# A change to a kernel

A Trainium2 kernel in raw Bass. Each change is traced through the code before it is run; then its result is given, and at the end why.

## The inputs

From the reference program:

~~~python
D_MODEL = 1024
BATCH = 1
SEQ = 1024
DEPTH = 1
DEC_BATCH = 8
DEC_SEQ = 1
PAST_LEN = 2048
PAGE_SIZE = 128
HEAD_DIM = 64
DIL_GROUPS = ((128, 1), (512, 4), (2048, 16))
N_GROUPS = 3
HEADS_PER_GROUP = 4
N_DIL_HEADS = N_GROUPS * HEADS_PER_GROUP
DIL_WIDTH = N_DIL_HEADS * HEAD_DIM
DIL_OUT = HEADS_PER_GROUP * HEAD_DIM
BLOCK = 128
POOL_WINDOWS = (2, 4, 8, 16)
POOL_GROUP = 128
POOL_WIDTH = POOL_GROUP * len(POOL_WINDOWS)
POOL_STATE = max(POOL_WINDOWS) - 1
MEM_LEN = 256
MEM_HEADS = 4
MEM_HEAD_DIM = 128
MEM_WIDTH = MEM_HEADS * MEM_HEAD_DIM
N_BUCKETS = 32
MAX_DISTANCE = 2048
D_FF = 2816
N_BRANCH = 3
IN_COLS = 3 * DIL_WIDTH + POOL_WIDTH + MEM_WIDTH + N_BRANCH * D_MODEL
EPS = 1e-6
NEG_INF = -1e30
kernel_name = "hybrid_dilated_pool_memory_decoder_step"
_drawn_inputs = setup_inputs
def setup_inputs(seed: int = 0) -> dict:
    key = jax.random.key(seed)
    ks = iter(jax.random.split(key, 40))
    f32 = jnp.float32
    def nrm(shape, scale):
        return jax.random.normal(next(ks), shape, f32) * scale
    def gain(shape):
        return 1.0 + nrm(shape, 0.1)
    D = D_MODEL
    inp = {}
    inp["x_prompt"] = nrm((BATCH, SEQ, D), 1.0)
    inp["x_sample"] = nrm((DEC_BATCH, DEC_SEQ, D), 1.0)
    for g, (win, dil) in enumerate(DIL_GROUPS):
        inp["cache_win%d_kv" % g] = nrm((DEPTH, DEC_BATCH, min(win, PAST_LEN), 2, HEADS_PER_GROUP, HEAD_DIM), 1.0)
    inp["state_pool"] = nrm((DEPTH, DEC_BATCH, POOL_STATE, POOL_WIDTH), 1.0)
    inp["cache_mem_kv"] = nrm((DEPTH, DEC_BATCH, MEM_LEN, 2, MEM_HEADS, MEM_HEAD_DIM), 1.0)
    inp["mem_prompt"] = nrm((BATCH, MEM_LEN, D), 1.0)
    inp["rel_bias"] = nrm((N_BUCKETS, N_DIL_HEADS), 0.5)
    inp["g_ffn1"] = gain((DEPTH, D))
    inp["w1_gate"] = nrm((DEPTH, D, D_FF), D ** -0.5)
    inp["w1_up"] = nrm((DEPTH, D, D_FF), D ** -0.5)
    inp["w1_down"] = nrm((DEPTH, D_FF, D), D_FF ** -0.5)
    inp["g_mix"] = gain((DEPTH, D))
    inp["w_in"] = nrm((DEPTH, D, IN_COLS), D ** -0.5)
    inp["w_pool"] = nrm((DEPTH, len(POOL_WINDOWS), POOL_GROUP, POOL_GROUP), POOL_GROUP ** -0.5)
    inp["pool_scale"] = gain((DEPTH, POOL_WIDTH))
    inp["g_mem"] = gain((DEPTH, D))
    inp["w_mem_kv"] = nrm((DEPTH, D, 2 * MEM_WIDTH), D ** -0.5)
    inp["w_oa"] = nrm((DEPTH, DIL_OUT, D), DIL_OUT ** -0.5)
    inp["w_ob"] = nrm((DEPTH, POOL_WIDTH, D), POOL_WIDTH ** -0.5)
    inp["w_oc"] = nrm((DEPTH, MEM_WIDTH, D), MEM_WIDTH ** -0.5)
    inp["w_out"] = nrm((DEPTH, D, D), D ** -0.5)
    inp["g_ffn2"] = gain((DEPTH, D))
    inp["w2_gate"] = nrm((DEPTH, D, D_FF), D ** -0.5)
    inp["w2_up"] = nrm((DEPTH, D, D_FF), D ** -0.5)
    inp["w2_down"] = nrm((DEPTH, D_FF, D), D_FF ** -0.5)
    inp["g_final"] = gain((D,))
    return inp
def setup_inputs(seed=0):
    import zlib
    import numpy as np
    out = dict(_drawn_inputs(seed))
    spreads = {}
    factors = {}
    for name, (base, spread) in spreads.items():
        noise = np.random.default_rng([zlib.crc32(name.encode()), seed]).standard_normal(out[name].shape)
        drawn = base * np.exp(spread * noise) if base else spread * noise
        out[name] = __import__('jax').numpy.asarray(drawn.astype(out[name].dtype))
    for name, factor in factors.items():
        out[name] = (out[name] * factor).astype(out[name].dtype)
    return out
~~~

## The kernel

This version passes the check below. Parts that the changes do not touch are left out, as marked.

~~~python
from contextlib import ExitStack
import numpy as np
import concourse.bass as bass
from concourse import mybir
F32 = mybir.dt.float32
F32R = mybir.dt.float32r
ALU = mybir.AluOpType
ACT = mybir.ActivationFunctionType
AX_X = mybir.AxisListType.X
P = 128
D = 1024
SEQ = 1024
NS = 8
T = SEQ + NS
KD = D // P
CHUNKS = ((0, 352), (352, 352), (704, 328))
NCH = len(CHUNKS)
CH = CHUNKS[0][1]
TB = SEQ // P
# ... lines 20 to 25 left out
    def __init__(self, eng, sem, base=0):
        self.eng, self.sem, self.base, self.n = eng, sem, base, 0
# ... lines 28 to 36 left out
class Stage:
    def __init__(self, nc, name):
        self.nc, self.name, self.ctx = nc, name, ExitStack()
    def __enter__(self):
        return self
    def __exit__(self, *e):
        return self.ctx.__exit__(*e)
    def sbuf(self, name, shape, dt=F32):
        return self.ctx.enter_context(self.nc.sbuf_tensor(f"{self.name}_{name}", shape, dt))
    def sem(self, name):
        sem = self.nc.alloc_semaphore(f"{self.name}_{name}")
        SEMS.append(sem)
        return sem
    def block(self):
        return self.ctx.enter_context(self.nc.Block())
# ... lines 52 to 56 left out
    def __init__(self, nc, ctx):
        self.raw = ctx.enter_context(nc.sbuf_tensor("stream_raw", [P, KD, 2 * P], F32))
        self.high, self.low = ([ctx.enter_context(nc.sbuf_tensor(f"stream_{part}{t}", [P, KD, P], F32R))
                                for t in range(2)] for part in ("high", "low"))
        self.arrived = nc.alloc_semaphore("stream_arrived")
        self.rounded = nc.alloc_semaphore("stream_rounded")
        self.split = nc.alloc_semaphore("stream_split")
        self.base = 0
    def load(self, sp, n, w, col, i=None):
        if not isinstance(n, int) or n > 0:
            sp.wait_ge(self.split, 2 * n)
        first = col if i is None else col(i)
        sp.dma_start(self.raw[:, :, :], w[:, :, bass.ds(first, 2 * P)]).then_inc(self.arrived, 16)
# ... lines 70 to 82 left out
    def __init__(self, st, m, which):
        self.m, self.which = m, which
        self.high = st.sem("part_high")
        self.low = st.sem("part_low")
# ... lines 87 to 104 left out
        rows = st.sbuf("table", [NG * HG, NG, 384])
# ... lines 106 to 111 left out
        turned = st.sem("turned")
# ... lines 113 to 122 left out
        m.bias_stored = st.sem("stored")
        block = st.block()
# ... lines 125 to 262 left out
    def __init__(self, parts, parts_from, norm=None, roots_from=NCH):
        self.parts, self.parts_from, self.norm, self.roots_from = parts, parts_from, norm, roots_from
    def tensor(self, pe, c):
        if c >= self.parts_from:
            pe.wait_ge(self.parts.low, (c + 1) * KD)
        if self.norm and c == NCH - 1:
            pe.wait_ge(self.norm.rooted, NCH)
    def scalar(self, act):
        for c in range(self.parts_from, NCH):
            for k in range(KD):
                self.parts.scalar_high(act, k, c)
        for c in range(self.roots_from, NCH):
            self.norm.scalar_root(act, c)
    def vector(self, dve):
        for c in range(self.parts_from, NCH):
            for k in range(KD):
                self.parts.vector_low(dve, KD * c + k + 1, k, c)
    def vector_inverts(self, dve, chunks):
        for c in chunks:
            if c >= self.roots_from:
                self.norm.vector_invert(dve, c)
                dve.wait_ge(self.norm.inverted, c + 1)
class Norm:
    def __init__(self, st, m, which, banks):
        self.m, self.banks = m, banks
        self.parts = Parts(st, m, which)
        self.sq = st.sbuf("sq", [P, 2, CH])
        self.ssum = st.sbuf("ssum", [P, T])
        self.squared = st.sem("squared")
        self.summed = st.sem("summed")
        self.meaned = st.sem("meaned")
        self.rooted = st.sem("rooted")
        self.inverted = st.sem("inverted")
# ... lines 296 to 307 left out
        if self.banks[c] in self.banks[:c]:
# ... lines 309 to 326 left out
def ffn(nc, m, name, w_gate, w_up, w_down, rest, next_norm, then):
    with Stage(nc, name) as st:
# ... lines 329 to 352 left out
        block = st.block()
# ... lines 354 to 445 left out
        def _(dve):
# ... lines 447 to 463 left out
            def pair(i, more, start=False):
                order = Count(dve, own, i * (3 * GU_UNITS))
                for n in range(GU_UNITS):
                    t, c = divmod(n, NCH)
                    gate, hid, by = silu[:, n % 2, width(c)], up[:, width(c)], m.rstd[:, chunk(c)]
# ... lines 469 to 510 left out
            def _(gp):
                norm.pool_clear(gp)
                for n in range(LATE):
                    norm.add(gp, n, n % 2, n // KD)
        stream.base += PAIRS
    return Rest(norm.parts, NCH - 1, norm, 1) if norm else None
def final(nc, m, g_final, y_prompt, y_sample):
    BLOCKS = TB + 1
    with Stage(nc, "final") as st:
# ... lines 520 to 524 left out
        turned = st.sem("turned")
# ... lines 526 to 531 left out
        block = st.block()
        yp = y_prompt.rearrange("a (b p) d -> p (a b) d", p=P)
        def rows(b):
# ... lines 535 to 538 left out
        def _(pe):
            for b in range(BLOCKS):
                if b >= 4:
                    pe.wait_ge(normed, b - 3)
                for k in range(KD):
                    last = pe.transpose(m.ps[rows(b), 2 * (b % 4) + k // 4, (k % 4) * P:(k % 4 + 1) * P],
                                        m.x[:, k, b * P:min((b + 1) * P, T)], m.ident[:, :])
                last.then_inc(turned, 1)
        @block.scalar
        def _(act):
            def square(b):
# ... lines 550 to 552 left out
                act.activation(junk[rows(b), b % 2, :], flat(b), ACT.Square,
                               accum_out=stat[rows(b), 0, b:b + 1]).then_inc(squared, 1)
# ... lines 555 to 561 left out
        def _(dve):
            dve.wait_ge(gain_in, 16)
            def shift(b):
                dve.wait_ge(squared, b + 1)
                dve.tensor_scalar(stat[rows(b), 1, b:b + 1], stat[rows(b), 0, b:b + 1], 1.0 / D, EPS, ALU.mult,
                                  ALU.add).then_inc(shifted, 1)
            shift(0)
            for b in range(BLOCKS):
# ... lines 570 to 572 left out
                dve.reciprocal(stat[rows(b), 2, b:b + 1], stat[rows(b), 1, b:b + 1]).then_inc(inverted, 1)
                dve.wait_ge(inverted, b + 1)
                dve.scalar_tensor_tensor(tok[rows(b), b, :], flat(b), stat[rows(b), 2, b:b + 1], gain[rows(b), :],
                                         ALU.mult, ALU.mult).then_inc(normed, 1)
        @block.sync
        def _(sp):
            sp.dma_start(gain[:, :], g_final.partition_broadcast(P)).then_inc(gain_in, 16)
            for b in range(TB):
                sp.wait_ge(normed, b + 1)
                sp.dma_start(yp[:, b, :], tok[:, b, :]).then_inc(out_done, 16)
            sp.wait_ge(normed, BLOCKS)
            sp.dma_start(y_sample.rearrange("n a d -> (n a) d"), tok[0:NS, TB, :]).then_inc(out_done, 16)
            sp.wait_ge(out_done, 16 * BLOCKS)
GROUPS = ((128, 1), (512, 4), (2048, 16))
NG = len(GROUPS)
HG = 4
DH = 64
GW = HG * DH
QKV = NG * GW
NPOOL = 4
POOL_W = NPOOL * P
MH = 4
MEM = 256
MEM_W = MH * P
Z_COL = 3 * QKV
QM_COL = Z_COL + POOL_W
GATE_COL = QM_COL + MEM_W
NEG = -1e30
REACH = 128
RES = GW + 2 * HG
class Product:
    def __init__(self, st, m, w, cols, pairs, then, banks=2 * NCH):
        self.banks = banks
        self.m, self.w, self.cols, self.pairs, self.then = m, w, cols, pairs, then
        self.base = m.stream.base
        self.done = st.sem("product_done")
# ... lines 609 to 618 stand in the diff
                rest.tensor(pe, c)
            pe.wait_ge(self.taken, i * (2 * NCH) + (n + 1))
            for k in range(KD):
                if ready is not None and t == 0:
                    pe.wait_ge(ready, c * KD + (k + 1))
                last = product(pe, self.m.ps[:, n % self.banks, width(c)], stream.high[t][:, k, :], stream.low[t][:, k, :],
                               self.m.uh[:, k, chunk(c)], self.m.ul[:, k, chunk(c)], k == 0, k == KD - 1)
            last.then_inc(self.done, 1)
            if after is not None:
                after(n)
    def tensor(self, pe, rest=None):
        with pe.Fori(0, self.pairs) as i:
            self.tensor_pair(pe, i, rest=rest)
    def scalar_next(self, act, i, t):
        act.wait_ge(self.done, i * (2 * NCH) + (t + 1) * NCH)
        self.m.stream.split_high(act, self.base + i + 1, t)
    def scalar(self, act):
        with act.Fori(0, self.pairs) as i:
            for t in range(2):
# ... lines 638 to 646 stand in the diff
                self.m.stream.split_low(dve, self.base + i + 1, t)
            if after is not None:
                after(n)
    def vector(self, dve, take, rest=None):
        self.vector_start(dve)
        if rest is not None:
            rest.vector(dve)
# ... lines 654 to 662 stand in the diff
    def close(self):
        self.m.stream.base += self.pairs
def scaled(dve, m, c, out, src):
    return dve.tensor_tensor(out, src, m.rstd[:, chunk(c)], ALU.mult)
# ... lines 667 to 722 stand in the diff
        falling = logit[:, 1, :, :]
        prob = st.sbuf("prob", [P, 2, HG, 2 * P])
        turned = st.sbuf("turned", [P, 2, 2, HG, P])
        neg = st.sbuf("neg", [P, 2, HG])
        res = st.sbuf("res", [P, TB, RES])
        bias_in = st.sem("bias_in")
        bias_ready = st.sem("bias_ready")
        kv_turned = st.sem("kv_turned")
        kv_taken_dve = st.sem("kv_taken_dve")
        kv_taken_act = st.sem("kv_taken_act")
        scored = st.sem("scored")
        logits = st.sem("logits")
        maxed = st.sem("maxed")
        negated = st.sem("negated")
        exped = st.sem("exped")
        p_turned = st.sem("p_turned")
        p_taken_act = st.sem("p_taken_act")
        p_taken_dve = st.sem("p_taken_dve")
        weighed = st.sem("weighed")
        res_taken = st.sem("res_taken")
        stored = st.sem("stored")
        block = st.block()
# ... lines 745 to 756 stand in the diff
                sp.dma_start(falling[:, i, :], tile).then_inc(bias_in, 16)
            n_out = 0
            for b in range(TB):
                for part in range(max(1, P // length)):
                    rows = min(P, length)
                    r, l0 = divmod(b * P + part * rows, length)
                    t_first = l0 * dil + r
                    if t_first >= SEQ - kept or g == 2:
                        n_out += 1
                        if part == 0:
                            sp.wait_ge(kv_taken_act if b % 2 else kv_taken_dve, b // 2 + 1)
                        l_out = l0 - (SEQ - kept) // dil
                        dst = kv_out.rearrange("(l r) c -> r l c", r=dil)[r, l_out:l_out + rows, :]
                        sp.dma_start(dst, kv[part * rows:(part + 1) * rows, b, :]).then_inc(stored, 16)
            for b in range(TB):
                sp.wait_ge(res_taken, b + 1)
                for part in range(max(1, P // length)):
                    rows = min(P, length)
                    r, l0 = divmod(b * P + part * rows, length)
                    dst = m.group_out.rearrange("(l r) g c -> r l g c", r=dil)[r, l0:l0 + rows, g, :]
                    m.res_out += 1
                    sp.dma_start(dst, res[part * rows:(part + 1) * rows, b, :]).then_inc(m.res_stored, 16)
            sp.wait_ge(stored, 16 * n_out)
        @block.tensor
        def _(pe):
            def scores(b):
                if b >= 2:
                    pe.wait_ge(logits, b - 1)
                for i, h in enumerate(head_at):
                    rows = slice(DH * (h % 2), DH * (h % 2) + DH)
# ... lines 787 to 791 left out
                last.then_inc(scored, 1)
            def turn(b):
                pe.wait_ge(exped, HG * (b + 1))
                if b > 0:
                    pe.wait_ge(p_taken_act, b)
                    pe.wait_ge(p_taken_dve, b)
                for kb in range(0 if blocks[b][1] else 1, 2):
                    for i in range(HG):
                        last = pe.transpose(m.ps[:, 4 + kb, i * P:(i + 1) * P], prob[:, b % 2, i, kb * P:(kb + 1) * P],
                                            m.ident[:, :])
                last.then_inc(p_turned, 1)
            def weigh(b):
                pe.wait_ge(p_taken_act, b + 1)
                pe.wait_ge(p_taken_dve, b + 1)
# ... lines 806 to 808 left out
                if b >= 2:
                    pe.wait_ge(res_taken, b - 1)
                for i, h in enumerate(head_at):
                    first = 0 if blocks[b][1] else 1
# ... lines 813 to 816 left out
                last.then_inc(weighed, 1)
            scores(0)
            scores(1)
            for b in range(TB):
                if b >= 2:
                    pe.wait_ge(kv_taken_act if b % 2 else kv_taken_dve, b // 2)
                for i in range(4):
                    last = pe.transpose(m.ps[:, 6 + b % 2, i * P:(i + 1) * P], qkv[:, 2 + i, b * P:(b + 1) * P],
                                        m.ident[:, :])
                last.then_inc(kv_turned, 1)
            for b in range(TB):
                turn(b)
                if b + 2 < TB:
                    scores(b + 2)
                weigh(b)
        @block.scalar
        def _(act):
            def exps(b):
                act.wait_ge(negated, b + 1)
                if b >= 2:
                    act.wait_ge(p_turned, b - 1)
                w = seen(b)
# ... lines 839 to 846 stand in the diff
            exps(0)
            for b in range(TB):
                act.wait_ge(p_turned, b + 1)
                if b >= 2:
                    act.wait_ge(weighed, b - 1)
                act.activation(turned[:, b % 2, 1, :, :], m.ps[:, 5, :].rearrange("p (i q) -> p i q", i=HG),
                               ACT.Copy).then_inc(p_taken_act, 1)
                if b + 1 < TB:
                    exps(b + 1)
        @block.vector
        def _(dve):
            dve.wait_ge(bias_in, 16 * HG)
            dve.tensor_copy(bias[:, :, :], falling[:, :, ::-1]).then_inc(bias_ready, 1)
            dve.wait_ge(bias_ready, 1)
            if length < P:
                dve.memset(bias[length:P, :, P:P + length], NEG).then_inc(bias_ready, 1)
                dve.wait_ge(bias_ready, 2)
            def soft(b):
                w = seen(b)
                dve.wait_ge(scored, b + 1)
                if b >= 2:
                    dve.wait_ge(exped, HG * (b - 1))
                src = m.ps[:, 2 * (b % 2):2 * (b % 2) + 2, :].rearrange("p a (i k) -> p (a i) k", k=2 * P)
                dve.scalar_tensor_tensor(logit[:, b % 2, :, w], src[:, :, w], DH ** -0.5, bias[:, :, w], ALU.mult,
                                         ALU.add).then_inc(logits, 1)
                dve.wait_ge(logits, b + 1)
                dve.tensor_reduce(res[:, b, GW + HG:GW + 2 * HG], logit[:, b % 2, :, w], AX_X,
                                  ALU.max).then_inc(maxed, 1)
# ... lines 875 to 882 stand in the diff
            copy_kv(0)
            soft(0)
            for b in range(2, TB, 2):
                copy_kv(b)
            for b in range(TB):
                if b + 1 < TB:
                    soft(b + 1)
                dve.wait_ge(p_turned, b + 1)
                if b >= 2:
                    dve.wait_ge(weighed, b - 1)
                if blocks[b][1]:
                    dve.tensor_copy(turned[:, b % 2, 0, :, :], m.ps[:, 4, :].rearrange("p (i q) -> p i q", i=HG)
                                    ).then_inc(p_taken_dve, 1)
                else:
                    dve.sem_inc(p_taken_dve, 1)
                if b >= 1:
                    dve.wait_ge(weighed, b)
                    dve.tensor_copy(res[:, b - 1, 0:GW], m.ps[:, 6 + (b - 1) % 2, 0:GW]).then_inc(res_taken, 1)
            dve.wait_ge(weighed, TB)
            dve.tensor_copy(res[:, TB - 1, 0:GW], m.ps[:, 6 + (TB - 1) % 2, 0:GW]).then_inc(res_taken, 1)
class MemoryKeys:
    MT = MEM // P
    def __init__(self, st, nc, m, mem_prompt, w_mem_kv, new_mem_kv):
        self.nc, self.m, self.mem_prompt = nc, m, mem_prompt
        self.out = new_mem_kv.rearrange("a n (t p) c h e -> p (a n t) (c h e)", p=P)
        self.w_v = w_mem_kv.rearrange("a (k p) f -> p (a k) f", p=P)
        self.kv = st.sbuf("kv", [P, self.MT, 2 * MEM_W])
# ... lines 910 to 921 left out
        self.turned = st.sem("turned_sem")
# ... lines 923 to 941 left out
    def scalar(self, act, proj):
        act.wait_ge(self.tok_in, 16)
        for t in range(self.MT):
            act.activation(self.turned_m[:, 4 * t:4 * t + 4, :].rearrange("p a f -> p (a f)"), self.tok[:, t, :], ACT.Square,
                           accum_out=self.stat[:, 0, t:t + 1]).then_inc(self.squared, 1)
# ... lines 947 to 1006 left out
def merge(nc, m, name, branch, first, w_in, w_o, bh, bl, kt, then, late, side_job=None):
    with Stage(nc, name) as st:
# ... lines 1009 to 1012 left out
        side = side_job(st) if side_job else None
# ... lines 1014 to 1025 left out
        block = st.block()
        units = 2 * NCH
        pairs = KD // 2
# ... lines 1029 to 1158 left out
            def _(gp):
                side.gpsimd(gp)
# ... lines 1161 to 1163 left out
        pairs = KD // 2
        proj = Product(st, m, w_out, lambda i: i * (2 * P), pairs, then)
# ... lines 1166 to 1168 left out
        block = st.block()
# ... lines 1170 to 1173 left out
        def _(sp):
            proj.load(sp)
        @block.tensor
        def _(pe):
            def mean(n):
                if n > NCH:
                    norm.tensor_mean(pe, n - NCH - 1, (pairs - 1) * units + n)
            proj.tensor_pair(pe, 0, ready=mix_low)
            with pe.Fori(1, pairs - 1) as i:
                proj.tensor_pair(pe, i)
            proj.tensor_pair(pe, pairs - 1, after=mean)
            norm.tensor_mean(pe, NCH - 1, pairs * units)
# ... lines 1186 to 1228 left out
        def _(gp):
            norm.pool_clear(gp)
            with gp.Fori(0, pairs) as i:
                for n in range(units):
                    norm.add(gp, i * units + n, n % 2, n % NCH)
# ... lines 1234 to 1237 left out
PAD = 16
def pool_values(nc, m, z, w_in, then, caches, new_kv):
    rows = NS * HG
    with Stage(nc, "samp") as st:
        proj = Product(st, m, w_in, lambda i: i * (2 * P) + Z_COL, NPOOL // 2, then, banks=NCH)
# ... lines 1243 to 1249 left out
        prob = st.sbuf("prob", [rows, NG, REACH + 1])
# ... lines 1251 to 1264 left out
        scored = st.sem("scored")
        own = st.sem("own")
        logits = st.sem("logits")
        new_scored = st.sem("new_scored")
        rowed = st.sem("rowed")
        maxed = st.sem("maxed")
        exped = st.sem("exped")
# ... lines 1272 to 1274 left out
        weighed = st.sem("weighed")
        block = st.block()
        flat = prob[:, :, :].rearrange("p g r -> p (g r)")
        def take(dve, i, t, c, src):
            out = z[:, i * 2 + t, PAD + CHUNKS[c][0]:PAD + CHUNKS[c][0] + CHUNKS[c][1]]
            return scaled(dve, m, c, out, src)
# ... lines 1281 to 1420 left out
        def _(act):
            for t in range(2):
                proj.scalar_next(act, 0, t)
            proj.scalar_next(act, 1, 0)
            act.wait_ge(maxed, 1)
            act.activation(flat, flat, ACT.Exp, bias=small[:, 1:2], accum_out=small[:, 2:3]).then_inc(exped, 1)
            proj.scalar_next(act, 1, 1)
# ... lines 1428 to 1431 left out
        proj = Product(st, m, w_in, lambda i: i * (2 * P) + QM_COL, MH // 2, then, banks=NCH)
# ... lines 1433 to 1436 left out
        first = st.sbuf("first", [P, PAD])
# ... lines 1438 to 1441 left out
        top = st.sbuf("top", [P, TB, HG])
# ... lines 1443 to 1448 left out
        turned = st.sem("turned")
# ... lines 1450 to 1452 left out
        ready = st.sem("ready")
# ... lines 1454 to 1456 left out
        exped = st.sem("exped")
# ... lines 1458 to 1461 left out
        block = st.block()
        maxima = [part[:, :, g, GW + HG:RES] for g in range(NG)]
        def take(dve, i, t, c, src):
            return scaled(dve, m, c, q[:, i * 2 + t, chunk(c)], src)
# ... lines 1466 to 1484 left out
        def _(sp):
            proj.load(sp)
# ... lines 1487 to 1610 left out
def memory_attention(nc, m, q, kt, kt_in):
    MT = MEM // P
    scale = P ** -0.5
    with Stage(nc, "mematt") as st:
        v = st.sbuf("v", [P, MT, MEM_W])
        v_in = st.sem("v_in")
        prob = st.sbuf("prob", [P, 2, MH, MEM])
        turned_p = st.sbuf("turned_p", [P, 2, MT, MH, P])
        stat = st.sbuf("stat", [P, 2, 4, MH])
        scored = st.sem("scored")
        own = st.sem("own")
        negated = st.sem("negated")
        exped = st.sem("exped")
        normal = st.sem("normal")
        p_turned = st.sem("p_turned")
        p_taken_act = st.sem("p_taken_act")
        p_taken_dve = st.sem("p_taken_dve")
        weighed = st.sem("weighed")
        res_taken = st.sem("res_taken")
        stored = st.sem("stored")
        block = st.block()
        @block.sync
        def _(sp):
            sp.dma_start(v[:, :, :], m.mem_v).then_inc(v_in, 16)
            for b in range(TB):
                sp.wait_ge(res_taken, b + 1)
                sp.dma_start(m.mem_out[:, :, b * P:(b + 1) * P], q[:, :, b * P:(b + 1) * P]).then_inc(stored, 16)
            sp.wait_ge(stored, 16 * TB)
        @block.tensor
        def _(pe):
            def scores(b):
                if b >= 2:
                    pe.wait_ge(exped, MH * (b - 1))
                for h in range(MH):
                    last = pe.matmul(m.ps[:, 2 * (b % 2) + h // 2, (h % 2) * MEM:(h % 2 + 1) * MEM],
                                     q[:, h, b * P:(b + 1) * P], kt[:, h, :], start=True, stop=True)
                last.then_inc(scored, 1)
            def turn(b):
                pe.wait_ge(normal, b + 1)
                if b >= 1:
                    pe.wait_ge(p_taken_act, b)
                    pe.wait_ge(p_taken_dve, b)
                for t in range(MT):
                    for h in range(MH):
                        last = pe.transpose(m.ps[:, 4 + t, h * P:(h + 1) * P], prob[:, b % 2, h, t * P:(t + 1) * P],
                                            m.ident[:, :])
                last.then_inc(p_turned, 1)
# ... lines 1658 to 1678 left out
        def _(act):
            def exps(b):
# ... lines 1681 to 1683 left out
                for h in range(MH):
                    act.activation(prob[:, b % 2, h, :], m.ps[:, 2 * (b % 2) + h // 2, (h % 2) * MEM:(h % 2 + 1) * MEM],
                                   ACT.Exp, bias=stat[:, b % 2, 1, h:h + 1], scale=scale,
                                   accum_out=stat[:, b % 2, 2, h:h + 1]).then_inc(exped, 1)
# ... lines 1688 to 1704 left out
        def _(dve):
            order = Count(dve, own)
            def top(b):
# ... lines 1708 to 1710 left out
                src = m.ps[:, 2 * (b % 2):2 * (b % 2) + 2, :].rearrange("p a (i k) -> p (a i) k", k=MEM)
# ... lines 1712 to 1728 left out
class SampleMemory:
    MT = MEM // P
    ROWS = NS * MH
    def __init__(self, st, m, cache):
        self.m, self.scale = m, P ** -0.5
        self.c_v = cache.rearrange("a n (t p) c h e -> p (a n) t c (h e)", p=P)
        self.keys = st.sbuf("keys", [P, 2, self.MT, MEM_W])
# ... lines 1736 to 1738 left out
        self.prob = st.sbuf("prob", [self.ROWS, self.MT, P])
# ... lines 1740 to 1748 left out
        self.scored = st.sem("key_scored")
        self.rowed = st.sem("rowed")
        self.own = st.sem("side_own")
        self.maxed = st.sem("maxed")
        self.exped = st.sem("exped")
# ... lines 1754 to 1756 left out
        self.weighed = st.sem("weighed")
    U_TOK, U_SPREAD, U_ROWS, U_COLS, U_WEIGH = 0, 2, 20, 26, 28
    def gpsimd(self, gp):
        for n in range(NS):
            if n >= 2:
                gp.wait_ge(self.scored, n - 1)
            gp.dma_start(self.keys[:, n % 2, :, :], self.c_v[:, n, :, 0, :]).then_inc(self.key_in[n % 2], 16)
        for n in range(NS):
            if n >= 2:
                gp.wait_ge(self.weighed, n - 1)
            gp.dma_start(self.vals[:, n % 2, :, :], self.c_v[:, n, :, 1, :]).then_inc(self.val_in[n % 2], 16)
# ... lines 1768 to 1804 left out
    def vector(self, dve, u):
# ... lines 1806 to 1810 left out
        if off == 0 and 0 <= n < NS:
            dve.wait_ge(self.spread, n + 1)
            dve.wait_ge(self.key_in[n % 2], 16 * (n // 2 + 1))
            keys = self.keys[:, n % 2, :, :]
# ... lines 1815 to 1837 left out
    def scalar(self, act):
        act.wait_ge(self.maxed, 1)
        act.activation(self.flat, self.flat, ACT.Exp, bias=self.small[:, 1:2], scale=self.scale,
                       accum_out=self.small[:, 2:3]).then_inc(self.exped, 1)
class Memory:
    pass
def decoder_step(nc, i, o):
    SEMS.clear()
    m = Memory()
    with ExitStack() as ctx:
        def sb(name, shape, dt=F32):
            return ctx.enter_context(nc.sbuf_tensor(name, shape, dt))
# ... lines 1850 to 1852 left out
        m.rstd = sb("rstd", [P, T])
        m.ident = sb("ident", [P, P])
# ... lines 1855 to 1859 left out
        m.s_qkv = sb("s_qkv", [P, 6 * NG, NS])
# ... lines 1861 to 1865 left out
        m.ps = ctx.enter_context(nc.psum_tensor("ps", [P, 8, 512], F32))
        m.bias_rows = nc.dram_tensor("bias_rows", (NG, NG * HG, 384), F32).ap()
        m.group_out = nc.dram_tensor("group_out", (SEQ, NG, RES), F32).ap()
        m.att_out = nc.dram_tensor("att_out", (P, 2, SEQ), F32).ap()
        m.pool_out = nc.dram_tensor("pool_out", (P, NPOOL, SEQ), F32).ap()
        m.mem_kt = nc.dram_tensor("mem_kt", (P, MH, MEM), F32).ap()
        m.mem_v = nc.dram_tensor("mem_v", (P, MEM // P, MEM_W), F32).ap()
        m.mem_out = nc.dram_tensor("mem_out", (P, MH, SEQ), F32).ap()
        m.new_scores = nc.dram_tensor("new_scores", (NS, HG, NG), F32).ap()
        m.own_in, m.inv_in = i["const_own"], i["const_inv"]
        gains = [i[n] for n in ("g_ffn1", "g_mix", "g_mem", "g_ffn2", "g_final")]
        w_in = i["w_in"].rearrange("a (k p) f -> p (a k) f", p=P)
        w_out = i["w_out"].rearrange("a (k p) f -> p (a k) f", p=P)
        w_o = [i[n].rearrange("a (k p) f -> p (a k) f", p=P) for n in ("w_oa", "w_ob", "w_oc")]
        def gates(branch):
            return w_in, GATE_COL + branch * D
        w_gate1, w_gate2 = (i[n].rearrange("a (k p) f -> p (a k) f", p=P) for n in ("w1_gate", "w2_gate"))
        rest = load_tokens(nc, m, i, gains, (w_gate1, 0))
# ... lines 1884 to 1893 stand in the diff
                            [o[f"new_win{g}_kv_sample"] for g in range(NG)])
                clear_semaphores(nc)
                q = queries.sbuf("q", [P, MH, T])
                kt = queries.sbuf("kt", [P, MH, MEM])
                kt_in = queries.sem("kt_in")
                memory_queries(nc, m, q, z, w_in, gates(1), kt, kt_in, i["state_pool"], i["w_pool"], o["new_pool_prompt"],
                               o["new_pool_sample"])
            memory_attention(nc, m, q, kt, kt_in)
        with nc.sbuf_tensor("mix", [P, KD, T], F32, side="right") as mix:
            m.mix = mix
            for branch, name, kt, then, late, job in (
# ... lines 1905 to 1907 left out
                with Stage(nc, f"branch_{name}") as st:
                    high, low = (st.sbuf(n, [P, kt, T], F32R) for n in ("high", "low"))
                    merge(nc, m, f"merge_{name}", branch, branch == 1, w_in, w_o[branch], high, low, kt, then, late, job)
            rest = mix_out(nc, m, w_out, G_FFN2, (w_gate2, 0))
# ... lines 1912 to 1922 left out
    for g, (_, dil) in enumerate(GROUPS):
# ... lines 1924 to 1950 left out
~~~

## The check

Each version is built for the chip and then run in the instruction-level simulator with its race detector on. The run must end, and the outputs must be finite and agree with the reference within bounds. A version can fail by a data race, a semaphore race, a deadlock, NaN or inf, wrong values, a read of memory that it has not written, or a refusal by the build. The simulator fills memory that was never written with NaN and refuses most reads of bytes that still belong to an earlier tile.

## Change 1, to the kernel above

~~~diff
--- before.py
+++ after.py
@@ -609,10 +609,12 @@
         self.taken = st.sem("product_taken")
     def load(self, sp):
         self.m.stream.load_all(sp, self.pairs, self.w, self.cols, self.then)
-    def tensor_pair(self, pe, i, ready=None, after=None, rest=None):
+    def tensor_pair(self, pe, i, ready=None, after=None, rest=None, before=None):
         stream = self.m.stream
         for n in range(2 * NCH):
             t, c = divmod(n, NCH)
+            if before is not None:
+                before(n)
             if c == 0:
                 pe.wait_ge(stream.split, (self.base + i) * 2 + (t + 1))
             if rest is not None:
@@ -638,9 +640,11 @@
                 self.scalar_next(act, i, t)
     def vector_start(self, dve):
         dve.sem_inc(self.taken, self.banks)
-    def vector_pair(self, dve, i, take, after=None):
+    def vector_pair(self, dve, i, take, after=None, before=None):
         for n in range(2 * NCH):
             t, c = divmod(n, NCH)
+            if before is not None:
+                before(n)
             dve.wait_ge(self.done, i * (2 * NCH) + (n + 1))
             take(dve, i, t, c, self.m.ps[:, n % self.banks, width(c)]).then_inc(self.taken, 1)
             if c == NCH - 1:
@@ -654,9 +658,22 @@
             rest.vector_inverts(dve, range(NCH))
         with dve.Fori(0, self.pairs) as i:
             self.vector_pair(dve, i, take)
-    def tensor_beside(self, pe, beside):
+    def tensor_with(self, pe, side, rest=None):
         for i in range(self.pairs):
-            self.tensor_pair(pe, i, after=lambda n: beside(i * (2 * NCH) + n))
+            self.tensor_pair(pe, i, rest=rest, before=lambda n: side.tensor(pe, i * (2 * NCH) + n))
+    def scalar_with(self, act, side):
+        for i in range(self.pairs):
+            for t in range(2):
+                for c in range(NCH):
+                    side.scalar(act, i * (2 * NCH) + t * NCH + c)
+                self.scalar_next(act, i, t)
+    def vector_with(self, dve, take, side):
+        self.vector_start(dve)
+        for i in range(self.pairs):
+            self.vector_pair(dve, i, take, before=lambda n: side.vector(dve, i * (2 * NCH) + n))
+    def tensor_beside(self, pe, beside, rest=None):
+        for i in range(self.pairs):
+            self.tensor_pair(pe, i, after=lambda n: beside(i * (2 * NCH) + n), rest=rest)
     def vector_beside(self, dve, take, beside):
         for i in range(self.pairs):
             self.vector_pair(dve, i, take, after=lambda n: beside(i * (2 * NCH) + n))
@@ -667,56 +684,240 @@
 def blocks_of(g):
     in_residue = SEQ // GROUPS[g][1] // P
     return [(b, in_residue > 1 and b % in_residue != 0) for b in range(TB)]
-def attention(nc, m, g, w_in, new_kv, then, side_job=None, rest=None):
+def project(nc, m, g, w_in, qkv, then, side_job=None, beside_job=None, rest=None):
+    dil = GROUPS[g][1]
+    with Stage(nc, f"qkv{g}") as st:
+        side = side_job(st) if side_job else None
+        beside = beside_job(st) if beside_job else None
+        proj = Product(st, m, w_in, lambda i: i * QKV + g * GW, 3, then, banks=NCH if side or beside else 2 * NCH)
+        block = st.block()
+        def take(dve, i, t, c, src):
+            n_l = (min(CHUNKS[c][0] + CHUNKS[c][1], SEQ) - CHUNKS[c][0]) // dil
+            l0 = CHUNKS[c][0] // dil
+            if c == NCH - 1:
+                at = i * (2 * NG) + (2 * g + t)
+                dve.tensor_tensor(m.s_qkv[:, bass.ds(at, 1), :], src[:, SEQ - CHUNKS[c][0]:].unsqueeze(1),
+                                  m.rstd[:, SEQ:T].unsqueeze(1), ALU.mult)
+            out = qkv[:, bass.ds(i * 2 + t, 1), 0:SEQ].rearrange("p a (r l) -> p (a r) l", r=dil)[:, :, l0:l0 + n_l]
+            by = m.rstd[:, CHUNKS[c][0]:CHUNKS[c][0] + n_l * dil]
+            return dve.tensor_tensor(out, src[:, 0:n_l * dil].rearrange("p (l r) -> p r l", r=dil),
+                                     by.rearrange("p (l r) -> p r l", r=dil), ALU.mult)
+        @block.sync
+        def _(sp):
+            proj.load(sp)
+        @block.tensor
+        def _(pe):
+            if side:
+                proj.tensor_with(pe, side, rest)
+            else:
+                proj.tensor_beside(pe, lambda u: beside.tensor(pe, u), rest)
+        @block.scalar
+        def _(act):
+            if rest:
+                rest.scalar(act)
+            if side:
+                proj.scalar_with(act, side)
+            else:
+                beside.scalar(act, proj)
+        @block.vector
+        def _(dve):
+            if side:
+                proj.vector_with(dve, take, side)
+            else:
+                proj.vector_start(dve)
+                if rest is not None:
+                    rest.vector(dve)
+                    rest.vector_inverts(dve, range(NCH))
+                proj.vector_beside(dve, take, lambda u: beside.vector(dve, u))
+        @block.gpsimd
+        def _(gp):
+            (side or beside).gpsimd(gp)
+        proj.close()
+class Attention:
+    RING = 3
+    def __init__(self, st, nc, m, g, qkv, new_kv):
+        self.nc, self.m, self.g, self.qkv = nc, m, g, qkv
+        self.dil = GROUPS[g][1]
+        self.length = SEQ // self.dil
+        self.blocks = blocks_of(g)
+        self.kv_out = new_kv.rearrange("a n t c h d -> (a n t) (c h d)")
+        self.kv = st.sbuf("kv", [P, self.RING, 2 * GW])
+        self.bias = st.sbuf("bias", [P, HG, 2 * P])
+        self.logit = st.sbuf("logit", [P, HG, 2 * P])
+        self.prob = st.sbuf("prob", [P, HG, 2 * P])
+        self.turned = st.sbuf("turned", [P, 2, HG, P])
+        self.neg = st.sbuf("neg", [P, HG])
+        self.res = st.sbuf("res", [P, 2, RES])
+        self.bias_in = st.sem("bias_in")
+        self.bias_ready = st.sem("bias_ready")
+        self.kv_turned = st.sem("kv_turned")
+        self.kv_taken = st.sem("kv_taken")
+        self.scored = st.sem("scored")
+        self.logits = st.sem("logits")
+        self.maxed = st.sem("maxed")
+        self.negated = st.sem("negated")
+        self.exped = st.sem("exped")
+        self.p_turned = st.sem("p_turned")
+        self.p_taken_act = st.sem("p_taken_act")
+        self.p_taken_dve = st.sem("p_taken_dve")
+        self.weighed = st.sem("weighed")
+        self.res_taken = st.sem("res_taken")
+        self.kv_stored = [st.sem(f"kv_stored{i}") for i in range(self.RING)]
+        self.res_stored = [st.sem(f"res_stored{i}") for i in range(2)]
+        kept = SEQ - self.kv_out.shape[0]
+        self.keeps = [self.first_token(b) >= kept for b in range(TB)]
+    head_at = [2 * (i % 2) + i // 2 for i in range(HG)]
+    def first_token(self, b):
+        r, l0 = divmod(b * P, self.length)
+        return l0 * self.dil + r
+    def seen(self, b):
+        return slice(0 if self.blocks[b][1] else P, 2 * P)
+    def rows_of(self, dram, b, first):
+        r, l0 = divmod(b * P, self.length)
+        return dram.rearrange("(l r) c -> r l c", r=self.dil)[r, l0 - first:l0 - first + P, :]
+    def gpsimd(self, gp):
+        for i, h in enumerate(self.head_at):
+            row = self.m.bias_rows[self.g, self.g * HG + h, :]
+            gp.dma_start(self.logit[:, i, :], bass.AP(row.tensor, row.offset, [[1, P], [1, 2 * P]])
+                         ).then_inc(self.bias_in, 16)
+        kept = SEQ - self.kv_out.shape[0]
+        group_out = self.m.group_out[:, self.g, :]
+        for b in range(TB):
+            if self.keeps[b]:
+                gp.wait_ge(self.kv_taken, b + 1)
+                gp.dma_start(self.rows_of(self.kv_out, b, kept // self.dil), self.kv[:, b % self.RING, :]
+                             ).then_inc(self.kv_stored[b % self.RING], 16)
+            if b >= 1:
+                self.store_result(gp, group_out, b - 1)
+        self.store_result(gp, group_out, TB - 1)
+        for i in range(self.RING):
+            n = sum(self.keeps[i::self.RING])
+            if n:
+                gp.wait_ge(self.kv_stored[i], 16 * n)
+        for i in range(2):
+            gp.wait_ge(self.res_stored[i], 16 * (TB // 2))
+    def store_result(self, gp, group_out, b):
+        gp.wait_ge(self.res_taken, b + 1)
+        gp.dma_start(self.rows_of(group_out, b, 0), self.res[:, b % 2, :]).then_inc(self.res_stored[b % 2], 16)
+    def turn_keys(self, pe, b):
+        if b >= 2:
+            pe.wait_ge(self.res_taken, b - 1)
+        for i in range(4):
+            last = pe.transpose(self.m.ps[:, 7, i * P:(i + 1) * P], self.qkv[:, 2 + i, b * P:(b + 1) * P],
+                                self.m.ident[:, :])
+        last.then_inc(self.kv_turned, 1)
+    def scores(self, pe, b):
+        if b >= 1:
+            pe.wait_ge(self.logits, b)
+        w = self.seen(b)
+        for i, h in enumerate(self.head_at):
+            rows = slice(DH * (h % 2), DH * (h % 2) + DH)
+            last = pe.matmul(self.m.ps[:, 3 + i // 2, (i % 2) * 2 * P + w.start:(i % 2 + 1) * 2 * P],
+                             self.qkv[rows, h // 2, b * P:(b + 1) * P],
+                             self.qkv[rows, 2 + h // 2, (b - 1) * P + w.start:(b + 1) * P], start=True, stop=True)
+        last.then_inc(self.scored, 1)
+    def turn(self, pe, b):
+        pe.wait_ge(self.exped, HG * (b + 1))
+        if b >= 1:
+            pe.wait_ge(self.p_taken_act, b)
+            pe.wait_ge(self.p_taken_dve, b)
+        for kb in range(0 if self.blocks[b][1] else 1, 2):
+            for i in range(HG):
+                last = pe.transpose(self.m.ps[:, 5 + kb, i * P:(i + 1) * P], self.prob[:, i, kb * P:(kb + 1) * P],
+                                    self.m.ident[:, :])
+        last.then_inc(self.p_turned, 1)
+    def weigh(self, pe, b):
+        pe.wait_ge(self.p_taken_act, b + 1)
+        pe.wait_ge(self.p_taken_dve, b + 1)
+        pe.wait_ge(self.kv_taken, min(b + 2, TB))
+        first = 0 if self.blocks[b][1] else 1
+        for i, h in enumerate(self.head_at):
+            for kb in range(first, 2):
+                last = pe.matmul(self.m.ps[:, 7, h * DH:(h + 1) * DH], self.turned[:, kb, i, :],
+                                 self.kv[:, (b - 1 + kb) % self.RING, GW + h * DH:GW + (h + 1) * DH],
+                                 start=kb == first, stop=kb == 1)
+        last.then_inc(self.weighed, 1)
+    def tensor(self, pe, u):
+        j, odd = divmod(u, 2)
+        if odd:
+            if 1 <= j <= TB:
+                self.weigh(pe, j - 1)
+            return
+        if 1 <= j <= TB:
+            self.turn(pe, j - 1)
+        if j < TB:
+            self.turn_keys(pe, j)
+            self.scores(pe, j)
+    def scalar(self, act, u):
+        j, odd = divmod(u, 2)
+        if odd:
+            return
+        if 1 <= j <= TB:
+            b = j - 1
+            act.wait_ge(self.p_turned, b + 1)
+            if b >= 1:
+                act.wait_ge(self.weighed, b)
+            act.activation(self.turned[:, 1, :, :], self.m.ps[:, 6, :].rearrange("p (i q) -> p i q", i=HG),
+                           ACT.Copy).then_inc(self.p_taken_act, 1)
+        if j < TB:
+            act.wait_ge(self.kv_turned, j + 1)
+            before = j - self.RING
+            if before >= 0:
+                act.wait_ge(self.weighed, before + 2)
+                if self.keeps[before]:
+                    act.wait_ge(self.kv_stored[j % self.RING], 16 * sum(self.keeps[j % self.RING:before + 1:self.RING]))
+            act.activation(self.kv[:, j % self.RING, :], self.m.ps[:, 7, :], ACT.Copy).then_inc(self.kv_taken, 1)
+            act.wait_ge(self.negated, j + 1)
+            if j >= 1:
+                act.wait_ge(self.p_turned, j)
+            w = self.seen(j)
+            for i in range(HG):
+                act.activation(self.prob[:, i, w], self.logit[:, i, w], ACT.Exp, bias=self.neg[:, i:i + 1],
+                               accum_out=self.res[:, j % 2, GW + i:GW + i + 1]).then_inc(self.exped, 1)
+    def vector(self, dve, u):
+        j, odd = divmod(u, 2)
+        if odd:
+            if 1 <= j <= TB:
+                b = j - 1
+                dve.wait_ge(self.weighed, b + 1)
+                dve.tensor_copy(self.res[:, b % 2, 0:GW], self.m.ps[:, 7, 0:GW]).then_inc(self.res_taken, 1)
+            return
+        if u == 0:
+            dve.wait_ge(self.bias_in, 16 * HG)
+            dve.tensor_copy(self.bias[:, :, :], self.logit[:, :, ::-1]).then_inc(self.bias_ready, 1)
+            dve.wait_ge(self.bias_ready, 1)
+        if 1 <= j <= TB:
+            b = j - 1
+            dve.wait_ge(self.p_turned, b + 1)
+            if b >= 1:
+                dve.wait_ge(self.weighed, b)
+            if self.blocks[b][1]:
+                dve.tensor_copy(self.turned[:, 0, :, :], self.m.ps[:, 5, :].rearrange("p (i q) -> p i q", i=HG)
+                                ).then_inc(self.p_taken_dve, 1)
+            else:
+                dve.sem_inc(self.p_taken_dve, 1)
+        if j < TB:
+            self.soft(dve, j)
+    def soft(self, dve, b):
+        w = self.seen(b)
+        dve.wait_ge(self.scored, b + 1)
+        if b >= 1:
+            dve.wait_ge(self.exped, HG * b)
+        if b >= 2:
+            dve.wait_ge(self.res_stored[b % 2], 16 * (b // 2))
+        src = self.m.ps[:, 3:5, :].rearrange("p a (i k) -> p (a i) k", k=2 * P)
+        dve.scalar_tensor_tensor(self.logit[:, :, w], src[:, :, w], DH ** -0.5, self.bias[:, :, w], ALU.mult,
+                                 ALU.add).then_inc(self.logits, 1)
+        dve.wait_ge(self.logits, b + 1)
+        top = self.res[:, b % 2, GW + HG:GW + 2 * HG]
+        dve.tensor_reduce(top, self.logit[:, :, w], AX_X, ALU.max).then_inc(self.maxed, 1)
+        dve.wait_ge(self.maxed, b + 1)
+        dve.tensor_scalar(self.neg[:, :], top, -1.0, None, ALU.mult).then_inc(self.negated, 1)
+def attention(nc, m, g, qkv, new_kv):
     window, dil = GROUPS[g]
     length = SEQ // dil
     blocks = blocks_of(g)
     with Stage(nc, f"att{g}") as st:
-        qkv = st.sbuf("qkv", [P, 6, T])
-        with Stage(nc, f"qkv{g}") as pt:
-            proj = Product(pt, m, w_in, lambda i: i * QKV + g * GW, 3, then, banks=NCH if side_job else 2 * NCH)
-            side = side_job(pt) if side_job else None
-            block = pt.block()
-            def take(dve, i, t, c, src):
-                n_l = (min(CHUNKS[c][0] + CHUNKS[c][1], SEQ) - CHUNKS[c][0]) // dil
-                l0 = CHUNKS[c][0] // dil
-                if c == NCH - 1:
-                    at = i * (2 * NG) + (2 * g + t)
-                    dve.tensor_tensor(m.s_qkv[:, bass.ds(at, 1), :], src[:, SEQ - CHUNKS[c][0]:].unsqueeze(1),
-                                      m.rstd[:, SEQ:T].unsqueeze(1), ALU.mult)
-                out = qkv[:, bass.ds(i * 2 + t, 1), 0:SEQ].rearrange("p a (r l) -> p (a r) l", r=dil)[:, :, l0:l0 + n_l]
-                by = m.rstd[:, CHUNKS[c][0]:CHUNKS[c][0] + n_l * dil]
-                return dve.tensor_tensor(out, src[:, 0:n_l * dil].rearrange("p (l r) -> p r l", r=dil),
-                                         by.rearrange("p (l r) -> p r l", r=dil), ALU.mult)
-            @block.sync
-            def _(sp):
-                proj.load(sp)
-            @block.tensor
-            def _(pe):
-                if side:
-                    proj.tensor_beside(pe, lambda u: side.tensor(pe, u))
-                else:
-                    proj.tensor(pe, rest)
-            @block.scalar
-            def _(act):
-                if rest:
-                    rest.scalar(act)
-                if side:
-                    side.scalar(act, proj)
-                else:
-                    proj.scalar(act)
-            @block.vector
-            def _(dve):
-                if side:
-                    proj.vector_start(dve)
-                    proj.vector_beside(dve, take, lambda u: side.vector(dve, u))
-                else:
-                    proj.vector(dve, take, rest)
-            if side:
-                @block.gpsimd
-                def _(gp):
-                    side.gpsimd(gp)
-            proj.close()
         kv = st.sbuf("kv", [P, TB, 2 * GW])
         bias = st.sbuf("bias", [P, HG, 2 * P])
         logit = st.sbuf("logit", [P, 2, HG, 2 * P])
@@ -745,12 +946,10 @@
         head_at = [2 * (i % 2) + i // 2 for i in range(HG)]
         def seen(b):
             return slice(0 if blocks[b][1] else P, 2 * P)
-        res_before = 16 * m.res_out
         kv_out = new_kv.rearrange("a n t c h d -> (a n t) (c h d)")
         kept = kv_out.shape[0]
         @block.sync
         def _(sp):
-            sp.wait_ge(m.bias_stored, 16)
             for i, h in enumerate(head_at):
                 row = m.bias_rows[g, g * HG + h, :]
                 tile = bass.AP(row.tensor, row.offset, [[1, P], [1, 2 * P]])
@@ -839,8 +1038,6 @@
                 for i in range(HG):
                     act.activation(prob[:, b % 2, i, w], logit[:, b % 2, i, w], ACT.Exp, bias=neg[:, b % 2, i:i + 1],
                                    accum_out=res[:, b, GW + i:GW + i + 1]).then_inc(exped, 1)
-            if g:
-                act.wait_ge(m.res_stored, res_before)
             for b in range(1, TB, 2):
                 act.wait_ge(kv_turned, b + 1)
                 act.activation(kv[:, b, :], m.ps[:, 6 + b % 2, :], ACT.Copy).then_inc(kv_taken_act, 1)
@@ -875,8 +1072,6 @@
                 dve.wait_ge(maxed, b + 1)
                 dve.tensor_scalar(neg[:, b % 2, :], res[:, b, GW + HG:GW + 2 * HG], -1.0, None,
                                   ALU.mult).then_inc(negated, 1)
-            if g:
-                dve.wait_ge(m.res_stored, res_before)
             def copy_kv(b):
                 dve.wait_ge(kv_turned, b + 1)
                 dve.tensor_copy(kv[:, b, :], m.ps[:, 6 + b % 2, :]).then_inc(kv_taken_dve, 1)
@@ -1884,10 +2079,17 @@
         rest = ffn(nc, m, "ffn1", i["w1_gate"], i["w1_up"], i["w1_down"], rest, G_MIX, (w_in, 0))
         m.res_stored = nc.alloc_semaphore("res_stored")
         m.res_out = 0
-        for g in range(NG):
-            keys = (lambda st: MemoryKeys(st, nc, m, i["mem_prompt"], i["w_mem_kv"], o["new_mem_kv_prompt"])) if g == 1 else None
-            attention(nc, m, g, w_in, o[f"new_win{g}_kv_prompt"], (w_in, (g + 1) * GW if g + 1 < NG else Z_COL), keys,
-                      rest if g == 0 else None)
+        def then_qkv(g):
+            return w_in, (g + 1) * GW if g + 1 < NG else Z_COL
+        def group(g, qkv):
+            return lambda st: Attention(st, nc, m, g, qkv, o[f"new_win{g}_kv_prompt"])
+        with nc.sbuf_tensor("qkv_even", [P, 6, SEQ], F32) as qkv_even:
+            project(nc, m, 0, w_in, qkv_even, then_qkv(0), rest=rest,
+                    beside_job=lambda st: MemoryKeys(st, nc, m, i["mem_prompt"], i["w_mem_kv"], o["new_mem_kv_prompt"]))
+            with nc.sbuf_tensor("qkv_odd", [P, 6, SEQ], F32) as qkv_odd:
+                project(nc, m, 1, w_in, qkv_odd, then_qkv(1), side_job=group(0, qkv_even))
+                project(nc, m, 2, w_in, qkv_even, then_qkv(2), side_job=group(1, qkv_odd))
+            attention(nc, m, 2, qkv_even, o["new_win2_kv_prompt"])
         with Stage(nc, "queries") as queries:
             with nc.sbuf_tensor("z", [P, NPOOL, PAD + T], F32, side="right") as z:
                 pool_values(nc, m, z, w_in, (w_in, QM_COL), [i[f"cache_win{g}_kv"] for g in range(NG)],
~~~

### Trace

1. Hunks in order.
- `tensor_pair` and `vector_pair` gain `before`, called ahead of each unit n.
- `tensor_with`, `scalar_with` and `vector_with` call a side job at u = 6i+n. `tensor_beside` gains `rest`.
- `project` replaces the projection half of `attention`. It always uses `banks=NCH`, so banks 0–2.
- `Attention` is new: banks 3–7, a `kv` ring of 3, single `logit`/`prob`/`neg`, and `res` of 2 slots. Its DMAs go on gpsimd.
- The old `attention` loses its projection, `m.bias_stored` and the two `m.res_stored` waits.
- `decoder_step` gets `qkv_even` and `qkv_odd`, `[P, 6, SEQ]`. `MemoryKeys` moves from group 1 to group 0, beside `rest`.

2. Unit counts. There are three pairs of six units, so u = 0..17. In `tensor`, even u=2j does `turn(j-1)`, `turn_keys(j)` and `scores(j)`; odd u does `weigh(j-1)`. u=16 gives `turn(7)` and u=17 gives `weigh(7)`, so all TB=8 blocks run. The lambdas are called inside the same trip of i, so late binding does no harm.

3. Does Product still order its three banks? `vector_start` adds 3; unit n waits for `i * 6 + (n + 1)`, so take n-3 has finished before bank n%3 is rewritten. The attention banks 3–7 are disjoint from these.

4. Bank 7 has two writers and two readers. At u=0, `turn_keys(0)` writes and ACT copies to kv slot 0. At u=2, `turn_keys(1)` has no wait of its own, but `turn(0)` before it waits `exped` ≥ 4, and ACT, a strict FIFO, runs those exps after the kv copy. At u=3, `weigh(0)` waits `kv_taken` ≥ 2, so keys(1) are out. At u=4, `turn_keys(2)` waits `res_taken` ≥ 1, DVE's copy at u=3. The last, `weigh(7)`, waits `min(9, 8)` = 8 and `p_taken_dve` ≥ 8, which DVE gives after its copy at u=15. Every reuse is ordered.

5. The other banks. `scores(b)` waits `logits` ≥ b, so DVE has left banks 3–4. `head_at` is [0,2,1,3], so rows 0–63 write bank 3 and rows 64–127 write bank 4. The PSUM page of the Trainium skill makes different row tiles in one bank a collision; this placement keeps them apart. `turn(b)` waits both `p_taken` counts ≥ b before banks 5–6. In `weigh`, each head finishes its kb loop before the next head's start flag, so no open sum is lost.

6. Single buffers. `soft(b)` waits `exped` ≥ 4b before overwriting `logit` and `neg`. `exps(j)` waits `p_turned` ≥ j before `prob`. Both `turned` halves wait `weighed` ≥ b. The first half, when absent, is neither written nor read, because `w` starts at P and `first` is 1. `bias` is copied from `logit` after all four loads (64), and `bias_ready` is waited before `soft(0)` writes. Length is 1024 or 256 here, so the `length < P` memset is not needed.

7. Rings. kv slot at j=3: ACT waits `weighed` ≥ 2, and weigh(1) is the last reader of kv 0. At j=7, `before`=4, `weighed` ≥ 6. Stores: group 0 keeps only b=7 (token 896), landing at l 0..128. Group 1 keeps odd b, first = 512/4 = 128, again l 0..128. At j=4 in group 1, `kv_stored[1]` must reach 16, counting b=1 alone. `res`: `soft(2)` waits `res_stored[0]` ≥ 16, `soft(3)` waits slot 1. The final waits are 64 each, four stores per slot. No semaphore is shared by two stores in flight.

8. Could the engines lock? DVE at u=2 needs `p_turned` 1 and `scored` 2, both from PE at u=2; ACT at u=2 needs `negated` 2, issued by DVE before take 2. ACT then does `scalar_next(0,0)`, waiting `done` ≥ 3, which PE reaches without anything more from ACT. DVE's `split_low` follows. PE at u=3 needs `kv_taken` 2, already given. Middle: u=6 needs `exped` 12 (ACT u=4) and `res_taken` 2 (DVE u=5). gpsimd issues store(0) once `res_taken` is 1 and, in group 1, `kv_taken` is 2, before `soft(2)` needs it; store(1) follows `res_taken` 2. Last: u=17 needs ACT and DVE of u=16 only. No cycle appears.

9. qkv buffers. `project(1)` writes odd while `Attention(0)` reads even; `project(2)` writes even while `Attention(1)` reads odd. Each write covers SEQ columns, and scores read from `(b - 1) * P + w.start`, never negative because b=0 starts at P. Space: two 24 KiB buffers plus 24 KiB for `Attention` is about 73 KiB, against about 77 KiB for the old attention stage. That growth is not a concern.

10. `MemoryKeys` now shares a stage with `rest`. DVE runs `rest.vector` and `vector_inverts` first, ACT runs `rest.scalar` first, and neither needs a unit of this stage by the printed lines. The unread means must lie outside banks 0–5, since the earlier group-0 Product used six banks. Could `MemoryKeys` write them before ACT takes its roots? Its squares follow `rest.scalar` on ACT. If its transposes wait on the normalised tokens, the order holds; those lines are left out.

11. The removed `sp.wait_ge(m.bias_stored, 16)`. `Attention.gpsimd` and the group-2 sync read `m.bias_rows` with no printed wait. By the DMA page of the Trainium skill, only a completion semaphore orders such a read after the store. Is the store waited for elsewhere? The source sits in the table stage's SBUF, and `ffn1` opens its own stages before the first read; if the allocator reuses those bytes, something must have waited before the overwrite, since the earlier version passed. That argues for an unseen wait in the omitted lines, but does not prove it.

12. The `m.res_stored` waits. Groups 0 and 1 now drain their stores on gpsimd, and only group 2 adds to `m.res_out`, so a later wait for 16·`m.res_out` counts exactly group 2's stores. The removed waits guarded buffers of earlier groups' stores, now finished inside their stage.

13. Weighing. The pipelined core closes on banks, rings and counts. The open risks are a data race on `bias_rows`, possible if no omitted line waits, and, more weakly, a PSUM overlap of `MemoryKeys` with the means. The riskiest new access that closes is bank 7, by `pe.wait_ge(self.res_taken, b - 1)`, `pe.wait_ge(self.kv_taken, min(b + 2, TB))` and the waits on `exped` and `p_taken_dve`. The forecast leans to a pass, with a data race as the chief alternative.

Verdict before the run: it passes the check (chance of passing: 58 in 100).

### Result

The version failed with a semaphore race.

~~~text
SemaphoreRace: Pool (I-6193) clears semaphore 129:load_stored from 16 to 0 but is not ordered after these increments of it, which may then land after it:
  SP (I-72) (incremented it to 16)
~~~

## Trying a fix

Step 11 names the removed `sp.wait_ge(m.bias_stored, 16)`. That semaphore is the message's 129:load_stored: SP's I-72 raised it to 16, and Pool's I-6193 clears it with no ordering wait in between. Both readers of `m.bias_rows`, `Attention.gpsimd` and the group-2 sync block, need the wait before their bias loads.

~~~diff
--- before.py
+++ after.py
@@ -777,4 +777,5 @@
         return dram.rearrange("(l r) c -> r l c", r=self.dil)[r, l0 - first:l0 - first + P, :]
     def gpsimd(self, gp):
+        gp.wait_ge(self.m.bias_stored, 16)
         for i, h in enumerate(self.head_at):
             row = self.m.bias_rows[self.g, self.g * HG + h, :]
@@ -951,4 +952,5 @@
         @block.sync
         def _(sp):
+            sp.wait_ge(m.bias_stored, 16)
             for i, h in enumerate(head_at):
                 row = m.bias_rows[g, g * HG + h, :]
~~~

Pool itself now waits for 16 before its first bias load, so its later clear follows the increment, and SP repeats the wait for group 2. The count of 16 is the one the passing kernel used at the same stage, and no new wait depends on work after it, so no deadlock should arise. A hidden second fault remains possible: the `MemoryKeys` banks, or the group-2 result stores against the next stage. A pass is likelier. Chance of passing: 77 in 100.

The patched version passed the check.

The run confirms that the semaphore race is gone and none follows; the patched version was not run on a chip. The lines that store `m.bias_rows` and name the stage of `m.bias_stored` are left out, so that `m.bias_stored` is the message's 129:load_stored rests on its name `stored` and on this pass. The patch is a cure and undoes only the deletion of the wait. It gives up no overlap that the change set out to gain. "Both readers" "need the wait" is not shown by this pass, and SP's may be spare, since Pool has already waited in group 0.

## Why change 1 failed

The rule is the message's own: an increment not ordered before a clear may land after it. Before the change, SP's wait ahead of the row loads in `attention` protected the later `clear_semaphores(nc)`. The DMA page of the Trainium skill also asks for a wait before a DMA reads what an earlier one wrote; whether harm would occur on a chip was not run.

The trace in hindsight. Step 11 reached the right line, "The removed `sp.wait_ge(m.bias_stored, 16)`", and then went wrong. It argued for "an unseen wait in the omitted lines" from the earlier pass and a possible reuse of the source's SBUF bytes by `ffn1`. No printed line shows that reuse, and without it the earlier version needed no wait but the one being deleted. The message refutes an unseen wait on that semaphore: one ordered before Pool's clear would have ordered the clear after the increment.

Step 11 also asked only about the data, in `m.bias_rows` and in its SBUF source, and never followed the semaphore to `clear_semaphores(nc)`, printed in `decoder_step`. Of the printed lines, none in the failing version waits on `m.bias_stored`; that would have pointed to a semaphore race before the run. Step 13 named a data race as the chief alternative and a PSUM overlap as a weaker one, but no semaphore race. The order of the `m.bias_rows` reads for which it feared is given in the patched version by the waits on Pool and SP.

Step 9's first total is about 72 KiB, and by its own figures the space does not grow. Step 10's "must lie outside banks 0–5" does not follow: `rest.tensor` waits for `self.norm.rooted` of `NCH` before unit 2, so the earlier Product shows this only for banks 0 and 1.

To carry over. When a change deletes the wait on a DMA's semaphore or moves its reader to another engine, look for a remaining wait that orders both the new reader and any later clear of that semaphore after the DMA's increment. An earlier pass proves no other wait if the deleted one was there, unless the code shows an access ahead of it that needed one.
